# A change to a kernel

A Trainium2 kernel in raw Bass for eight cores. Each change is traced through the code before it is run; then its result is given, and at the end why.

## The inputs

From the reference program:

~~~python
D_MODEL = 2048
BATCH = 16
SEQ = 2048
DEPTH = 1
DEC_BATCH = 32
DEC_SEQ = 16
PAST_LEN = 2048
CHUNK = 64
Q_BLOCK = 128
HEAD_DIM = 128
SB_HEADS = 8
RET_HEADS = 8
SB_WIDTH = SB_HEADS * HEAD_DIM
RET_WIDTH = RET_HEADS * HEAD_DIM
MIX_WIDTH = SB_WIDTH + RET_WIDTH
IN_WIDTH = 4 * SB_WIDTH + 4 * RET_WIDTH
ROPE_BASE = 10000.0
EPS = 1e-6
def setup_inputs(seed: int = 0) -> dict:
    key = jax.random.key(seed)
    ks = jax.random.split(key, 11)
    f32 = jnp.float32
    nrm = jax.random.normal
    return {
        "x_prompt": nrm(ks[0], (BATCH, SEQ, D_MODEL), f32),
        "x_sample": nrm(ks[1], (DEC_BATCH, DEC_SEQ, D_MODEL), f32),
        "cache_sb_k": nrm(ks[2], (DEPTH, DEC_BATCH, PAST_LEN, SB_HEADS, HEAD_DIM), f32),
        "cache_sb_v": nrm(ks[3], (DEPTH, DEC_BATCH, PAST_LEN, SB_HEADS, HEAD_DIM), f32),
        "state_ret": nrm(ks[4], (DEPTH, DEC_BATCH, RET_HEADS, HEAD_DIM, HEAD_DIM), f32),
        "norm_pre": 1.0 + 0.05 * nrm(ks[5], (DEPTH, D_MODEL), f32),
        "w_in": nrm(ks[6], (DEPTH, D_MODEL, IN_WIDTH), f32) * (D_MODEL ** -0.5),
        "sb_head_norm": 1.0 + 0.05 * nrm(ks[7], (DEPTH, SB_WIDTH), f32),
        "ret_head_norm": 1.0 + 0.05 * nrm(ks[8], (DEPTH, RET_WIDTH), f32),
        "w_out": nrm(ks[9], (DEPTH, MIX_WIDTH, D_MODEL), f32) * (MIX_WIDTH ** -0.5),
        "norm_post": 1.0 + 0.05 * nrm(ks[10], (DEPTH, D_MODEL), f32),
    }
~~~

## The kernel

This version passes the check below. Parts that the changes do not touch are left out, as marked.

~~~python
import numpy as np
import concourse.bass as bass
import concourse.mybir as mybir
from concourse.bass_utils import run_bass_kernel_spmd
F32 = mybir.dt.float32
BF16 = mybir.dt.bfloat16
AF = mybir.ActivationFunctionType
ALU = mybir.AluOpType
D = 2048
NDC = 16
T = 2048
NTT = 16
NS = 64
TS = T + NS
HD = 128
NH = 8
EPS = 1e-6
QSCALE = HD ** -0.5
CB_IDENT, CB_NTRI, CB_NONES, CB_MASK, CB_ONESD, CB_SMASK, CB_SNTRI = 0, 128, 256, 384, 512, 640, 704
CB_W = 768
CF_DM, CF_DSM, CF_DW, CF_DR, CF_DWS, CF_DRS, CF_MSK = 0, 1024, 1536, 1544, 1552, 1560, 1568
CF_W = 1572
def _consts():
    p = np.arange(128)[:, None].astype(np.float64)
    f = np.arange(128)[None, :].astype(np.float64)
    cb = np.zeros((128, CB_W), np.float32)
    cb[:, CB_IDENT:CB_IDENT + 128] = (p == f)
    cb[:, CB_NTRI:CB_NTRI + 128] = -1.0 * (p >= f)
    cb[:, CB_NONES:CB_NONES + 128] = -1.0
    cb[:, CB_MASK:CB_MASK + 128] = (p < f)
    cb[:, CB_ONESD:CB_ONESD + 128] = 1.0 / 128.0
    p64 = np.arange(64)[:, None]
    f64 = np.arange(64)[None, :]
    same = (p64 // 16) == (f64 // 16)
    cb[:64, CB_SMASK:CB_SMASK + 64] = same & ((p64 % 16) < (f64 % 16))
    cb[:64, CB_SNTRI:CB_SNTRI + 64] = -1.0 * (same & (p64 >= f64))
    cf = np.zeros((128, CF_W), np.float32)
    lg = np.log(1.0 - 2.0 ** (-5.0 - np.arange(NH, dtype=np.float64)))
    for h in range(NH):
        j = np.arange(128)[:, None]
        i = np.arange(128)[None, :]
        samechunk = (j // 64) == (i // 64)
        earlier = (j // 64) < (i // 64)
        m = np.where(samechunk, np.exp(lg[h] * np.abs(i - j)), np.where(earlier, np.exp(lg[h] * (i - j)), 0.0))
        cf[:, CF_DM + h * 128:CF_DM + (h + 1) * 128] = m
        ms = np.where(same, np.exp(lg[h] * np.abs((f64 % 16) - (p64 % 16))), 0.0)
        cf[:64, CF_DSM + h * 64:CF_DSM + (h + 1) * 64] = ms
        cf[:, CF_DW + h] = np.exp(lg[h] * (127.0 - np.arange(128)))
        cf[:, CF_DR + h] = np.exp(lg[h] * (np.arange(128) + 1.0))
        cf[:64, CF_DWS + h] = np.exp(lg[h] * (15.0 - (np.arange(64) % 16)))
        cf[:64, CF_DRS + h] = np.exp(lg[h] * ((np.arange(64) % 16) + 1.0))
    for s in range(4):
        cf[:64, CF_MSK + s] = (np.arange(64) // 16 == s)
    half = 64
    inv = (10000.0 ** (-np.arange(half, dtype=np.float32) / half)).astype(np.float32)
    rope = np.zeros((NTT + 1, 128, 256), np.float32)
    for tt in range(NTT + 1):
        if tt < NTT:
            pos = (tt * 128 + np.arange(128)).astype(np.float32)
        else:
            pos = (T + (np.arange(128) % 16)).astype(np.float32)
        ang = (pos[:, None] * inv[None, :]).astype(np.float32)
        c = np.cos(ang.astype(np.float64))
        s = np.sin(ang.astype(np.float64))
        rope[tt, :, 0:64] = c
        rope[tt, :, 64:128] = c * QSCALE
        rope[tt, :, 128:192] = s
        rope[tt, :, 192:256] = s * QSCALE
    gam = np.exp(lg)
    return cb, cf, rope, gam
GAM = _consts()[3]
A_RING = (range(3), range(2))
class Arena:
    def __init__(self, nc, nbytes):
        self.t = nc.alloc_sbuf_tensor("arena", [128, nbytes // 4], F32)
        self.off = 0
        self.total = nbytes
    def alloc(self, free_shape, dtype):
        esz = 2 if dtype == BF16 else 4
        n = 1
        for s in free_shape:
            n *= s
        nb = (n * esz + 31) // 32 * 32
        assert self.off + nb <= self.total, f"arena overflow {self.off}+{nb}>{self.total}"
        ap = self.t[:, self.off // 4:(self.off + nb) // 4]
        self.off += nb
        if dtype == BF16:
            ap = ap.bitcast(BF16)
        ap = ap[:, 0:n]
        if len(free_shape) == 2:
            ap = ap.rearrange("p (a b) -> p a b", a=free_shape[0])
        elif len(free_shape) == 3:
            ap = ap.rearrange("p (a b c) -> p a b c", a=free_shape[0], b=free_shape[1])
        return ap
class Waiter:
    def __init__(self, h):
        self.h = h
        self.met = {}
    def wait_ge(self, sem, n):
        if n > self.met.get(sem.name, 0):
            self.h.wait_ge(sem, n)
            self.met[sem.name] = n
RET_QUOTA = ({0: 0, 1: 2, 2: 5, 3: 9}, {0: 0, 1: 2, 4: 3, 2: 5, 3: 7})
def geom(I, j):
    jj = j - 4 * I
    return (128 * jj if jj > 0 else 0), jj >= 0, 128 * jj
def schedule():
    cnt = {}
    steps = []
    emit = steps.append
    def up(name, by=1):
        cnt[name] = cnt.get(name, 0) + by
        return cnt[name]
    def at(name):
        return cnt.get(name, 0)
    queue = []
    slot_of, use_of = {}, {}
    pieces = []
    def load_next(slot, after):
        if queue:
            key = queue.pop(0)
            slot_of[key] = slot
            if key[0] == "wo":
                wpieces(len(pieces))
                emit(("woload", key[1], key[2], slot, after))
            else:
                use_of[key] = up(f"wuse{slot}")
                for c in (1, 2, 0, 3):
                    pieces.append(("wload", key[0], key[2], slot, after, c))
                if after is None:
                    wpieces(4)
    def wpieces(k=1):
        for _ in range(k):
            if pieces:
                emit(pieces.pop(0))
    def wkey(key):
        return slot_of[key], use_of[key]
    pend = []
    def flush():
        while pend:
            tick()
    gate_n = [0]
    def group():
        n = up("proj")
        if pend and n >= gate_n[0] + 2:
            flush()
        return n
    def gate_steps(s):
        flush()
        gate_n[0] = s[2]
        emit(s + (1,))
        pend.extend([None, s + (2,), s + (3,), s + (4,)])
    def tick():
        if pend:
            s = pend.pop(0)
            if s is not None:
                emit(s)
    def pull(gen):
        c = next(gen, None)
        tick()
        return c
    def drain(gen):
        while pull(gen) is not None:
            pass
        flush()
# ... lines 166 to 242 left out
    def skt(h, s):
        si = h * 4 + s
        for p in range(4):
            t = up("ktr")
            emit(("skt", si, p, t, sz_at.get(si - 1, 0), at("trk")))
            yield 0.23, True
        kts_at[si] = t
        if si + 2 < 32:
            emit(("cache", "k", si + 2, t))
    sz_at = {}
    def retention(seq):
        ntiles = NTT + seq
        todo = [(h, tt) for h in range(NH) for tt in range(ntiles)]
        info = {}
        later = []
        def next_later():
            s = later.pop(0)
            if s[0] == "dms":
                s = s + (group(),)
                for j in range(3):
                    later[j] = later[j] + s[-1:]
                emit(s)
                s = later.pop(0)
            emit(s)
        base = at("k")
        nst = len(todo)
        def sc_step(i):
            if 0 <= i - 2 < nst:
                d = info[i - 2]
                emit(("sc", d["h"], d["tt"], d["k"], at("outk"), at("U")))
        def dec_step(i):
            if 0 <= i - 1 < nst:
                d = info[i - 1]
                d["dec"] = up("dec" if d["tt"] < NTT else "sdec")
                emit(("dec", d["h"], d["tt"], d["k"], d["dec"], at("S4")))
        def out_step(i):
# ... lines 279 to 283 left out
            if tt < NTT:
                U = up("U")
# ... lines 286 to 308 left out
        cnt["k"] = base + nst
        gate_at = {}
        mask_k = {}
        Sb = {}
        if seq:
            emit(("e_end",))
        emit(("rope", todo[0][1], base + 1, 0))
        for i in range(nst + 2):
            if 0 <= i - 2 < nst:
                d = info[i - 2]
                cnt["trk"] = d["k"]
                emit(("tr", d["tt"], d["k"], d["dec"], at("ktr")))
                yield 0.17, True
            if i < nst:
                h, tt = todo[i]
                k = base + i + 1
                key = ("ret", seq, h)
                n = group()
                info[i] = d = dict(h=h, tt=tt, k=k, n=n)
                if i + 1 < nst:
                    emit(("rope", todo[i + 1][1], k + 1, info[i - 1]["n"] if i else 0))
                if tt == 0:
                    emit(("masks", h, mask_k.get(h - 2, base)))
                if tt == ntiles - 1:
                    mask_k[h] = k
                if seq and tt == 6:
                    emit(("sin", h, at("S4")))
# ... lines 336 to 382 left out
    def run_attention(seq, ret, blocks_order, pre):
        sbs = [(h, I) for h in range(NH) for I in blocks_order(h)]
        for i, (h, I) in enumerate(sbs):
# ... lines 386 to 406 left out
        def z(b):
            I, j, n = b["I"], b["j"], b["n"]
            if I < 4:
                b["diag"] = geom(I, j)[1]
                if b["diag"]:
                    b["nm"] = up("mask")
                emit(("z", b["h"], I, j, n, q_at[b["i"]], kt_at[seq, b["h"], j // 4], b["i"]))
                emit(("exp", I, j, n, b.get("nm", 0), r_read.get(n - 2, 0)))
            elif j == "new":
                b["diag"] = True
                b["nm"] = up("mask")
                emit(("z0", n, q_at[b["i"]], kt_at[seq, b["h"], 4], b["i"], b["h"]))
                emit(("exp0", n, b["nm"], r_read.get(n - 2, 0), b["h"]))
            else:
                b["diag"] = False
                si = b["h"] * 4 + j
                sz_at[si] = n
                emit(("zs", si, n, kts_at[si], b["i"]))
                emit(("exps", si, n))
        r_read = {}
        def cum(b):
            I, j, n = b["I"], b["j"], b["n"]
            if I < 4:
                if b["first"]:
                    emit(("rz", n))
                emit(("cum", I, j, n, b["first"], b["last"], b["diag"], b.get("nm", 0), at("r")))
                if not b["last"]:
                    r_read[n] = up("r")
            elif j == "new":
                emit(("cum0", n, b["nm"]))
            else:
                emit(("cums", b["h"] * 4 + j, n))
        def am(b):
            if b["diag"]:
                emit(("am", b["I"], b["j"], b["n"]) if b["I"] < 4 else ("am0", b["n"]))
        def av(b):
            I, j, n = b["I"], b["j"], b["n"]
            if I < 4:
                emit(("av", b["h"], I, j, n, b["m"], b["diag"], b.get("nm", 0), b["first"], b["last"], kv_at[seq, b["h"], j // 4]))
            elif j == "new":
                emit(("av0", n, b["m"], b["nm"], kv_at[seq, b["h"], 4], b["h"]))
            else:
                si = b["h"] * 4 + j
                emit(("avs", si, n, b["m"], b["last"]))
                if si + 2 < 32:
                    emit(("cache", "v", si + 2, n))
            cnt["blk_av"] = n
            if b["last"]:
                w = 512 if I < 4 else NS
                m = b["m"]
                while cdef:
                    ep()
                emit(("oev", m, n, w))
                cdef.append(None)
                cdef.append(("sq", m, w))
                cdef.append(None)
                cdef.append(("ms", m, w))
                cdef.append(("ep1a", m, w))
                cdef.append(("ep1b", m, w))
                cdef.append(("ep2", m, seq, b["h"], I, gc_at[b["i"]], b["i"]))
        ms_at = {}
        def ep():
            s = cdef.pop(0)
            if s is None:
                return
            if s[0] == "ms":
                ms_at[s[1]] = group()
            if s[0] in ("ms", "ep1a", "ep1b", "ep2"):
                s = s + (ms_at[s[1]],)
            emit(s)
            if s[0] == "ms":
                ep()
            if s[0] == "ep2":
                up("ep")
        def rt(us):
            while us > 0:
                c = pull(ret)
                if c is None:
                    return
                us -= c[0]
        def finish(gen, cur):
            us = 0.0
            while cur[0]:
                c = pull(gen)
                us += c[0] if c else 0.0
                if c is None or c[1]:
                    cur[0] = None
            return us
# ... lines 495 to 498 left out
        for si, (h, I) in enumerate(sbs):
# ... lines 500 to 504 left out
            A = pre(inproj(seq, nxt[0], nxt[1])) if nxt else iter(())
# ... lines 506 to 508 left out
            L = len(blks)
# ... lines 510 to 512 left out
            for bi, b in enumerate(blks):
                nb = blks[bi + 1] if bi + 1 < L else (plans[si + 1][0] if nxt else None)
                sk = skt(h, bi + 1) if I == 4 and bi + 1 <= 3 else None
                for seg, share in enumerate((0.4, 0.7, 1.0)):
# ... lines 517 to 550 left out
                    if seg == 0:
                        if bi == L - 1 and A_live:
                            if cur[0] == "B":
                                doneB += finish(ret, cur)
                            drain(A)
                            A_live = False
                            cur[0] = None
                        wpieces()
                        if nb is not None:
                            z(nb)
                    if seg == 1:
                        cum(b)
                        if prev is not None:
                            av(prev)
                    if seg == 2:
                        am(b)
                    if cdef:
                        ep()
                if sk is not None:
                    drain(sk)
                prev = b
            debt[0] = cb_ - doneB
        finish(ret, cur)
        av(prev)
        rt(3.0)
        wpieces(len(pieces))
        while cdef:
            ep()
            rt(2.0)
    def out_projection(seq, mixed):
        ntiles = NTT + seq
        emit(("estart", seq, at("blk"), at("attn"), at("k"), at("ktr"), at("proj")))
        for tt in range(ntiles):
            A = norm_tile(1, tt) if mixed else iter(())
            w = 128 if tt < NTT else NS
            if tt == 0:
                emit(("exload", seq, tt, at("e") + 1))
            next(A, None)
            e = up("e")
            for c in range(4):
                emit(("emm", seq, tt, c, e))
                if c in (1, 2):
                    next(A, None)
            if tt + 2 < ntiles:
                emit(("yload", seq, tt + 2))
            emit(("merge", seq, tt, e))
            if tt + 1 < ntiles:
                emit(("exload", seq, tt + 1, e + 1))
        if mixed:
            drain(norm_tile(1, NTT))
    def plain(gen):
        return gen
# ... lines 603 to 612 left out
    todo = [norm_tile(0, tt) for tt in range(NTT)]
    def norms(k):
        for _ in range(k):
            if todo:
                yield from todo.pop(0)
    drain(norms(2))
    def first_block(gen):
        units = 0
        for c in gen:
            yield c
            units += c[1]
            if c[1] and units in (1, 4, 5):
                drain(norms(2))
            if c[1] and units == 1:
                load_next(1, ("norm", 0, 3))
                load_next(2, ("norm", 0, 7))
    def with_norms(gen):
        if len(todo) == NTT - 2:
            return first_block(gen)
        if not todo:
            return gen
        return mix(gen, norms(4))
    def mix(gen, other):
        acc = 0.0
        for c in gen:
            yield c
            acc += c[0]
            while c[1] and acc > 1.7:
                acc -= 1.7
                if next(other, None) is not None:
                    tick()
        for _ in other:
            tick()
    ret0 = retention(0)
    run_attention(0, ret0, lambda h: (0, 1, 2, 3), with_norms)
    emit(("yload", 0, 0))
    emit(("yload", 0, 1))
    drain(ret0)
    out_projection(0, True)
    for slot in (slot_of["wo", 0, 0], slot_of["wo", 0, 1]):
        load_next(slot, ("e", 4 * at("e")))
    wpieces(len(pieces))
    emit(("s_start",))
    for si in range(2):
        emit(("cache", "k", si, 0))
        emit(("cache", "v", si, 0))
    ret1 = retention(1)
    run_attention(1, ret1, lambda h: (0, 1, 4, 2, 3) if h else (0, 1, 2, 4, 3), plain)
    emit(("yload", 1, 0))
    emit(("yload", 1, 1))
    drain(ret1)
    out_projection(1, False)
    return steps
def build():
    nc = bass.Bass("TRN2", target_bir_lowering=False)
    def di(n, s):
        return nc.dram_tensor(n, s, F32, kind="ExternalInput").ap()
    def do(n, s):
        return nc.dram_tensor(n, s, F32, kind="ExternalOutput").ap()
    xp, xs = di("xp", [2, T, D]), di("xs", [NS, D])
    ck, cv = di("ck", [4, T, NH * HD]), di("cv", [4, T, NH * HD])
    sr = di("sr", [4, NH, HD, HD])
    w_in, w_out = di("w_in", [D, 8192]), di("w_out", [D, D])
    g1T_d, gsb_d, gr_d = di("g1T", [128, NDC]), di("gsb", [128, NH]), di("gr", [128, NH])
    gpost_d = di("gpost", [128, D])
    cb_d, cf_d, rope_d = di("cb", [128, CB_W]), di("cf", [128, CF_W]), di("rope", [NTT + 1, 128, 256])
    yp, ys = do("yp", [2, T, D]), do("ys", [NS, D])
    kp, vp = do("kp", [2, T, NH * HD]), do("vp", [2, T, NH * HD])
    spo = do("spo", [2, NH, HD, HD])
    ks, vs = do("ks", [NS, NH * HD]), do("vs", [NS, NH * HD])
    ss = do("ss", [4, NH, HD, HD])
    ytd = nc.dram_tensor("ytd", [2, NTT + 1, 128, NDC, 128], BF16, kind="Internal").ap()
# ... lines 685 to 687 left out
    def S(name):
        if name not in sem:
            sem[name] = nc.alloc_semaphore(name)
        return sem[name]
    ar = Arena(nc, (nc.sbuf_bytes_remaining // 32) * 32 - 384)
# ... lines 693 to 697 left out
    ar.off = xy
# ... lines 699 to 701 left out
    ar.off = xy
    KC = [ar.alloc([NTT, HD], BF16) for _ in range(2)]
    VC = [ar.alloc([NTT, HD], BF16) for _ in range(2)]
# ... lines 705 to 708 left out
    RN = ar.alloc([NS], BF16)
# ... lines 710 to 715 left out
    ar.off = end
    cb = ar.alloc([CB_W], BF16)
    cf = ar.alloc([CF_W - 1536], F32)
    gains = ar.alloc([NDC + 2 * NH], F32)
    astat = [ar.alloc([8], F32) for _ in range(2)]
    estat = ar.alloc([16], F32)
    cfd = [ar.alloc([128 + NS], F32) for _ in range(2)]
    tg = ar.alloc([512], F32)
    c_at = ar.off
    qTb = [ar.alloc([512], BF16) for _ in range(2)]
    csg = [ar.alloc([512], BF16) for _ in range(3)]
    kT123 = [ar.alloc([512], BF16) for _ in range(3)]
    V123 = [ar.alloc([4, HD], BF16) for _ in range(3)]
    kTb = [[ar.alloc([512], BF16)] + kT123 for _ in range(2)]
    Vhb = [[ar.alloc([4, HD], BF16)] + V123 for _ in range(2)]
    ce = ar.alloc([512], F32)
    csp = [ar.alloc([512], BF16) for _ in range(2)]
    ca = [ar.alloc([512], BF16) for _ in range(2)]
    cR = ar.alloc([512], BF16)
    csq = ar.alloc([512], BF16)
    crr = ar.alloc([512], F32)
    cstage = [ar.alloc([2, 256], F32) for _ in range(2)]
    kbf = ar.alloc([4, HD], BF16)
    ctf = ar.alloc([512], F32)
    yst = ar.alloc([512], BF16)
    c_end = ar.off
    ar.off = c_at
    ax[1] = [ar.alloc([D], F32) for _ in range(2)]
    axn[1] = [ar.alloc([D], BF16) for _ in range(2)]
    yin = [ar.alloc([NDC, 128], BF16) for _ in range(2)]
    assert ar.off <= c_end, (ar.off, c_end)
    ar.off = c_end
    d_at = ar.off
    dsg = [ar.alloc([512], BF16) for _ in range(3)]
    dtf = ar.alloc([512], F32)
    dsq = ar.alloc([512], BF16)
# ... lines 752 to 756 left out
    qd = [ar.alloc([HD], BF16) for _ in range(4)]
    kd = [ar.alloc([HD], BF16) for _ in range(5)]
    qkT = [ar.alloc([3 * HD], BF16) for _ in range(3)]
    scm = [ar.alloc([HD], BF16) for _ in range(3)]
    S32 = [ar.alloc([HD], F32) for _ in range(2)]
    Sbf = [ar.alloc([HD], BF16) for _ in range(2)]
    rt = [ar.alloc([2, 2, 64], F32) for _ in range(2)]
    d_end = ar.off
    ar.off = d_at
    gp = ar.alloc([D], F32)
    ex = [ar.alloc([512], F32) for _ in range(4)]
    etf = [ar.alloc([512], F32) for _ in range(2)]
    ejunk = ar.alloc([512], BF16)
    assert ar.off <= d_end, (ar.off, d_end)
    ar.off = d_at
    cbf = ar.alloc([CB_W], F32)
    pb = [nc.alloc_psum_tensor(f"pb{i}", [128, 512], F32)[:] for i in range(8)]
    PB = [pb[3], pb[4], pb[7]]
    EB = [pb[0], pb[1], pb[2], pb[5], pb[6]]
# ... lines 776 to 789 left out
    def proj(n):
        return PB[(n - 1) % 3]
    def proj_inc(n):
        return S(f"pd{(n - 1) % 3}")
    def proj_done(n):
        return (S(f"pd{(n - 1) % 3}"), (n - 1) // 3 + 1) if n > 0 else (S("pd0"), 0)
    def free_inc(n):
        return S(f"pf{(n - 1) % 3}")
# ... lines 798 to 803 left out
        elif s[0] in ("norm", "kvmm", "skvmm", "fmmm", "qkv", "gate", "souts"):
# ... lines 805 to 809 left out
    def proj_free(n):
        name, count = freed[max(n, 0)]
        return S(name), count
    def w_ready(ws, c):
        return S(f"w{ws[0]}{c}"), 16 * ws[1]
# ... lines 815 to 820 left out
    csg_n, dsg_n, xn_at, ms_prev, dms_prev, oe_at, u_at, un_at, sin_o = {}, {}, {}, {}, {}, {}, {}, {}, {0: 0}
# ... lines 822 to 824 left out
    n_U, n_dep, n_ep, n_blk = [0, 0], [0, 0], [0, 0], [0, 0]
# ... lines 826 to 828 left out
        kind = s[0]
# ... lines 830 to 865 left out
    def toks(tb):
        return (T, NS) if tb == 4 else (tb * 512, 512)
    def pe_program():
# ... lines 869 to 872 left out
        def h_ready(tiles):
            for tt in tiles:
                for n in ht[tt]:
                    pe.wait_ge(*proj_free(n))
        for s in steps:
# ... lines 878 to 984 left out
            elif kind == "cums":
                _, si, n = s
                sl = si % 4
                Z = pb[n % 2][:, 0:256]
# ... lines 989 to 1083 left out
            elif kind == "souts":
                _, h, k, n, un, sn, e = s
                O = ob[k % 2]
# ... lines 1087 to 1129 left out
    def act_program():
        act = Waiter(nc.scalar)
        af = nc.scalar.activation
        act.wait_ge(S("consts"), 80)
        for s in steps:
            kind = s[0]
            if kind == "nrm":
                _, seq, tt, a = s
                w = 128 if tt < NTT else NS
                R = len(A_RING[seq])
# ... lines 1140 to 1174 left out
            elif kind in ("exp", "exp0", "exps"):
# ... lines 1176 to 1187 left out
                act.wait_ge(S("sp_done"), n - 1)
                af(out=e_, in_=src, func=AF.Exp, bias=0.0).then_inc(S("e_done"), 1)
                act.wait_ge(S("e_done"), n)
                act.wait_ge(S("cum_done"), n - 2)
                act.wait_ge(S("R_done"), r2)
                if kind == "exps":
                    act.wait_ge(S("Rb_done"), si - 1)
                af(out=sp, in_=e_, func=AF.Ln, bias=1.0).then_inc(S("sp_done"), 1)
            elif kind in ("cum", "cum0", "cums"):
                if kind == "cum":
# ... lines 1198 to 1203 left out
                else:
                    n = s[2]
                    dst, src = ca[n % 2][:, 0:256], pb[n % 2][:, 0:256]
                act.wait_ge(S("cum_done"), n)
                act.wait_ge(S("av_done"), n - 2)
                af(out=dst, in_=src, func=AF.Exp, bias=0.0).then_inc(S("a_done"), 1)
            elif kind == "ep1a":
                _, m, w, n = s
                act.wait_ge(*proj_done(n))
                act.wait_ge(S("ep_done"), m - 1)
                af(out=crr[:, 0:w], in_=proj(n)[:, 0:w], func=AF.Ln, bias=EPS).then_inc(S("ln_done"), 1)
            elif kind == "ep1b":
                _, m, w, n = s
                act.wait_ge(S("ln_done"), m)
                af(out=crr[:, 0:w], in_=crr[:, 0:w], func=AF.Exp, scale=-0.5, bias=0.0).then_inc(S("rr_done"), 1)
            elif kind == "sin":
                _, h, sn = s
# ... lines 1221 to 1223 left out
            elif kind == "tr":
                _, tt, k, dn, t = s
                w = 128 if tt < NTT else NS
                act.wait_ge(S("tr_done"), k)
                act.wait_ge(S("o_done"), k - 3)
                nc.scalar.copy(out=qkT[k % 3][:, 0:3 * w], in_=trb[:, 0:3 * w]).then_inc(S("qkT_done"), 1)
            elif kind == "dep1a":
                _, w, e, n = s
                act.wait_ge(*proj_done(n))
                act.wait_ge(S("dep_done"), e - 1)
                af(out=drr[:, 0:w], in_=proj(n)[:, 0:w], func=AF.Ln, bias=EPS).then_inc(S("dln_done"), 1)
            elif kind == "dep1b":
                _, w, e, n = s
                act.wait_ge(S("dln_done"), e)
                af(out=drr[:, 0:w], in_=drr[:, 0:w], func=AF.Exp, scale=-0.5, bias=0.0).then_inc(S("drr_done"), 1)
            elif kind == "yload" and s[2] >= 2:
                _, seq, tt = s
                e = tt + 1 + seq * NTT
                w = 128 if tt < NTT else NS
                act.wait_ge(S("ys"), 16 * n_ep[seq])
                act.wait_ge(S("ds"), 16 * n_dep[seq])
                act.wait_ge(S("e_mm"), 4 * (e - 2))
                nc.scalar.dma_start(out=yin[(e - 1) % 2][:, :, 0:w], in_=ytd[seq, tt, :, :, 0:w]).then_inc(S(f"yi{e % 2}"), 16)
            elif kind == "estart":
                act.wait_ge(S("dep_done"), n_dep[s[1]])
# ... lines 1249 to 1273 left out
    def dve_program():
# ... lines 1275 to 1278 left out
        for s in steps:
# ... lines 1280 to 1382 left out
            elif kind == "oev":
                _, m, n, w = s
                dve.wait_ge(S("av_done"), n)
                dve.wait_ge(S("ep_done"), m - 1)
                v_.tensor_copy(out=ctf[:, 0:w], in_=pb[2][:, 0:w]).then_inc(S("O_out"), 1)
            elif kind == "ep2":
                _, m, seq, h, I, gn, i_, n = s
                w = toks(I)[1]
                dve.wait_ge(S("rr_done"), m)
                dve.wait_ge(S("sq_done"), m)
                dve.wait_ge(S("O_out"), m)
                v_.tensor_tensor(out=ctf[:, 0:w], in0=ctf[:, 0:w], in1=crr[:, 0:w], op=ALU.mult).then_inc(S("ctf2"), 1)
                dve.wait_ge(S("ctf2"), m)
                dve.wait_ge(*proj_free(csg_n[gn]))
                dve.wait_ge(S("ys"), 16 * (m - 1))
                v_.scalar_tensor_tensor(out=yst[:, 0:w], in0=ctf[:, 0:w], scalar=gsb[:, h:h + 1], in1=csg[i_ % 3][:, 0:w],
                                        op0=ALU.mult, op1=ALU.mult).then_inc(S("ep_done"), 1)
            elif kind == "rot":
                _, h, tt, k, n = s
                w = 128 if tt < NTT else NS
                X = proj(n)[0:w, 0:256].rearrange("p (a b c) -> p a b c", a=2, b=2)
                r4 = ra[0:w].rearrange("p (u t) b c -> p u t b c", u=2)
                dve.wait_ge(*proj_done(n))
                dve.wait_ge(S("u_done"), u_at.get(k - 5, 0))
                dve.wait_ge(*proj_done(un_at.get(k - 5, 0)))
                v_.tensor_copy(out=vt[k % 5][0:w], in_=proj(n)[0:w, 256:384])
                dve.wait_ge(S(f"rt{k % 2}"), 16 * ((k + 1) // 2))
                dve.wait_ge(S("qk_done"), k - 1)
                for u in range(2):
                    i = v_.tensor_tensor(out=r4[:, u], in0=X[:, :, u, :].unsqueeze(1).broadcast_to([w, 2, 2, 64]),
                                         in1=rt[k % 2][0:w], op=ALU.mult)
                i.then_inc(free_inc(n), 1)
            elif kind == "dg" and s[-1] == 4:
                _, b, n, gt, _ = s
                w = toks(b)[1]
                dve.wait_ge(S("dg"), 3 * gt)
                v_.tensor_tensor(out=dsg[gt % 3][:, 0:w], in0=proj(n)[:, 0:w], in1=tg[:, 0:w], op=ALU.mult).then_inc(free_inc(n), 1)
            elif kind == "sc":
                _, h, tt, k, ok, U = s
# ... lines 1422 to 1425 left out
                dve.wait_ge(S("o_done"), k - 3)
                v_.tensor_tensor(out=scm[k % 3][0:w, 0:w], in0=scb[0:w, 0:w], in1=m_, op=ALU.mult).then_inc(S("scm_done"), 1)
            elif kind == "out":
                _, seq, h, tt, k, n, U, sbr, so, e = s
                Sd = S32[h % 2]
                dve.wait_ge(S("u_done"), U)
                dve.wait_ge(S("dsq_done"), e)
                dve.wait_ge(S("dep_done"), e)
                v_.tensor_copy(out=dtf[:, tt % 4 * 128:(tt % 4 + 1) * 128], in_=ob[k % 2]).then_inc(S("oe_done"), 1)
                if tt == 0:
                    if so >= 2:
# ... lines 1437 to 1449 left out
                v_.tensor_copy(out=dtf[:, 0:NS], in_=ob[k % 2][:, 0:NS]).then_inc(S("oe_done"), 1)
# ... lines 1451 to 1496 left out
    def pool_program():
        pool = Waiter(nc.gpsimd)
        g_ = nc.gpsimd
        def used(after):
            if after is None:
                return
            if after[0] == "proj":
                pool.wait_ge(*proj_done(after[1]))
            elif after[0] == "norm":
                pool.wait_ge(*proj_done(xn_at[0, after[2]]))
            else:
                pool.wait_ge(S("e_mm"), after[1])
        for s in steps:
# ... lines 1510 to 1535 left out
            elif kind == "dec":
                _, h, tt, k, dn, sn = s
                if tt < NTT:
                    q = qk[k % 4]
                    pool.wait_ge(S("qk_done"), k)
                    pool.wait_ge(S("tr_done"), k - 4)
                    pool.wait_ge(S("u_done"), u_at.get(k - 5, 0))
                    g_.tensor_scalar(out=qd[k % 4], in0=q[:, 0, :], scalar1=cf[:, dr + h:dr + h + 1], scalar2=None, op0=ALU.mult)
                    g_.tensor_scalar(out=kd[k % 5], in0=q[:, 1, :], scalar1=cf[:, dw + h:dw + h + 1], scalar2=None, op0=ALU.mult
                                     ).then_inc(S("dec_done"), 1)
                else:
                    q = qk[k % 4][0:NS]
                    pool.wait_ge(S("qk_done"), k)
                    pool.wait_ge(S("tr_done"), k - 4)
                    pool.wait_ge(*proj_done(un_at.get(k - NTT - 1, 0)))
                    g_.tensor_scalar(out=qd[k % 4][0:NS], in0=q[:, 0, :], scalar1=cf[0:NS, drs + h:drs + h + 1], scalar2=None,
                                     op0=ALU.mult)
# ... lines 1553 to 1556 left out
            elif kind == "out":
                _, seq, h, tt, k, n, U, sbr, so, e = s
                if tt < NTT - 1:
                    pool.wait_ge(S("S_done"), U)
                    pool.wait_ge(S("o_done"), k)
                    g_.tensor_copy(out=Sbf[tt % 2], in_=S32[h % 2]).then_inc(S("Sbf_done"), 1)
            elif kind == "sq":
                _, m, w = s
                pool.wait_ge(S("O_out"), m)
                pool.wait_ge(*proj_done(ms_prev.get(m, 0)))
                g_.tensor_tensor(out=csq[:, 0:w], in0=ctf[:, 0:w], in1=ctf[:, 0:w], op=ALU.mult).then_inc(S("sq_done"), 1)
            elif kind == "dsq":
                _, w, e, k = s
                pool.wait_ge(S("oe_done"), k)
                pool.wait_ge(*proj_done(dms_prev.get(e, 0)))
                g_.tensor_tensor(out=dsq[:, 0:w], in0=dtf[:, 0:w], in1=dtf[:, 0:w], op=ALU.mult).then_inc(S("dsq_done"), 1)
            elif kind == "s_start":
                pool.wait_ge(S("e_mm"), n_E0)
            elif kind == "e_end":
                pool.wait_ge(S("e_add"), n_E0)
                for c in range(4):
                    pool.wait_ge(S(f"yo{c}"), 16 * NTT)
            elif kind == "cache":
                _, what, si, ev = s
                sl, h = si % 4, si // 4
                if what == "k":
                    pool.wait_ge(S("ktr_done"), ev)
                    src, dst, name = ck, KC, "kc"
                else:
                    pool.wait_ge(S("av_done"), ev)
                    src, dst, name = cv, VC, "vc"
                g_.dma_start(out=dst[si % 2], in_=src[sl, :, h * 128:(h + 1) * 128].rearrange("(j p) d -> p j d", p=128)
# ... lines 1589 to 1598 left out
    def sp_program():
        sp = Waiter(nc.sync)
        dma = nc.sync.dma_start
        out_n = {}
        def stored(name):
            out_n[name] = out_n.get(name, 0) + 16
            return S(name)
        for s in steps:
            kind = s[0]
            if kind == "xload":
                _, seq, tt = s
                R = len(A_RING[seq])
# ... lines 1611 to 1656 left out
            elif kind == "dep2":
# ... lines 1658 to 1662 left out
                else:
                    dma(out=ytd[seq, NTT, :, NH + h, 0:NS], in_=dyst[:, 0:NS]).then_inc(stored("ds"), 16)
            elif kind == "masks":
                _, h, k = s
                sp.wait_ge(S("scm_done"), k)
                dma(out=cfd[h % 2][:, 0:128], in_=cf_d[:, CF_DM + h * 128:CF_DM + (h + 1) * 128]).then_inc(S(f"masks{h % 2}"), 16)
                dma(out=cfd[h % 2][:, 128:128 + NS], in_=cf_d[:, CF_DSM + h * NS:CF_DSM + (h + 1) * NS]).then_inc(S(f"masks{h % 2}"), 16)
            elif kind == "sin":
                _, h, sn = s
                sp.wait_ge(S("snew"), 16 * h)
                dma(out=Sin32, in_=sr[:, h].rearrange("s d e -> d s e")).then_inc(S("sin"), 16)
            elif kind == "rope":
                _, tt, k, n = s
                sp.wait_ge(S("cb_ready"), 1)
                sp.wait_ge(*proj_free(n))
                dma(out=rt[k % 2], in_=rope_d[tt].rearrange("p (a b c) -> p a b c", a=2, b=2)).then_inc(S(f"rt{k % 2}"), 16)
            elif kind == "out":
                _, seq, h, tt, k, n, U, sbr, so, e = s
                if tt == NTT - 1:
                    sp.wait_ge(S("S_done"), U)
                    dma(out=spo[seq, h], in_=S32[h % 2]).then_inc(stored(f"so{h % 2}"), 16)
            elif kind == "souts":
                _, h, k, n, un, sn, e = s
                sp.wait_ge(*proj_free(un))
                dma(out=ss[:, h].rearrange("s d e -> d s e"), in_=Sin32).then_inc(stored("snew"), 16)
            elif kind == "estart":
                _, seq, n, m, k, t, pn = s
                sp.wait_ge(S("dep_done"), n_dep[seq])
                for name in ("so0", "so1", "ds") + (("snew",) if seq else ()):
                    sp.wait_ge(S(name), out_n[name])
                sp.wait_ge(S("S_done"), n_U[seq])
                dma(out=gp, in_=gpost_d).then_inc(S("gp"), 16)
            elif kind == "yload" and s[2] < 2:
                _, seq, tt = s
                e = tt + 1 + seq * NTT
                if tt == 0:
                    sp.wait_ge(S("cum_done"), n_blk[seq])
                    sp.wait_ge(S("ep_done"), n_ep[seq])
                    for name in ("stage0", "stage1"):
                        sp.wait_ge(S(name), out_n[name])
                for name in ("ys", "ds"):
                    sp.wait_ge(S(name), out_n[name])
                dma(out=yin[(e - 1) % 2], in_=ytd[seq, tt]).then_inc(S(f"y{tt}"), 16)
            elif kind == "exload":
                _, seq, tt, e = s
                for c in range(4):
                    if e > 1:
                        sp.wait_ge(S(f"yo{c}"), 16 * (e - 1))
                    if tt < NTT:
                        dma(out=ex[c], in_=xp[seq, tt * 128:(tt + 1) * 128, c * 512:(c + 1) * 512]).then_inc(S(f"xe{c}"), 16)
                    else:
                        dma(out=ex[c][0:NS], in_=xs[:, c * 512:(c + 1) * 512]).then_inc(S(f"xe{c}"), 16)
            elif kind == "e_end":
                for c in range(4):
                    sp.wait_ge(S(f"yo{c}"), 16 * NTT)
            elif kind == "merge":
                _, seq, tt, e = s
                for c in range(4):
                    sp.wait_ge(S("e_add"), 4 * e - 3 + c)
                    if tt < NTT:
                        dma(out=yp[seq, tt * 128:(tt + 1) * 128, c * 512:(c + 1) * 512], in_=ex[c]).then_inc(stored(f"yo{c}"), 16)
                    else:
                        dma(out=ys[:, c * 512:(c + 1) * 512], in_=ex[c][0:NS]).then_inc(stored(f"yo{c}"), 16)
# ... lines 1726 to 1735 left out
_CACHE = {}
def _get_prog():
    if "nc" not in _CACHE:
        _CACHE["nc"] = build()
    return _CACHE["nc"]
def make_in_maps(x_prompt, x_sample, cache_sb_k, cache_sb_v, state_ret, norm_pre, w_in, sb_head_norm,
                 ret_head_norm, w_out, norm_post, cores):
    cb, cf, rope, _ = _consts()
# ... lines 1744 to 1762 left out
def assemble(results, ncores):
    yp = np.concatenate([r["yp"] for r in results], axis=0)
    ys = np.concatenate([r["ys"].reshape(4, 16, D) for r in results], axis=0)
    kp = np.concatenate([r["kp"].reshape(2, T, NH, HD) for r in results], axis=0)[None]
    vp = np.concatenate([r["vp"].reshape(2, T, NH, HD) for r in results], axis=0)[None]
    spo = np.concatenate([r["spo"] for r in results], axis=0)[None]
    ks = np.concatenate([r["ks"].reshape(4, 16, NH, HD) for r in results], axis=0)[None]
    vs = np.concatenate([r["vs"].reshape(4, 16, NH, HD) for r in results], axis=0)[None]
    ss = np.concatenate([r["ss"] for r in results], axis=0)[None]
    return (yp, ys, kp, vp, spo, ks, vs, ss)
def kernel(x_prompt, x_sample, cache_sb_k, cache_sb_v, state_ret, norm_pre, w_in, sb_head_norm,
           ret_head_norm, w_out, norm_post):
    args = [np.asarray(a) for a in (x_prompt, x_sample, cache_sb_k, cache_sb_v, state_ret, norm_pre, w_in,
                                    sb_head_norm, ret_head_norm, w_out, norm_post)]
    nc = _get_prog()
    cores = list(range(8))
    maps = make_in_maps(*args, cores)
    res = run_bass_kernel_spmd(nc, maps, core_ids=cores)
    outs = assemble(res.results, 8)
    return tuple(np.ascontiguousarray(o, dtype=np.float32) for o in outs)
~~~

## The check

Each version is built for the chip and then run in the instruction-level simulator with its race detector on. The run must end, and the outputs must be finite and agree with the reference within bounds. A version can fail by a data race, a semaphore race, a deadlock, NaN or inf, wrong values, a read of memory that it has not written, or a refusal by the build. The simulator fills memory that was never written with NaN and refuses most reads of bytes that still belong to an earlier tile.

## Change 1, to the kernel above

~~~diff
--- before.py
+++ after.py
@@ -42,18 +42,18 @@
         samechunk = (j // 64) == (i // 64)
         earlier = (j // 64) < (i // 64)
         m = np.where(samechunk, np.exp(lg[h] * np.abs(i - j)), np.where(earlier, np.exp(lg[h] * (i - j)), 0.0))
-        cf[:, CF_DM + h * 128:CF_DM + (h + 1) * 128] = m
+        cf[:, CF_DM + h * 128:CF_DM + (h + 1) * 128] = m * QSCALE
         ms = np.where(same, np.exp(lg[h] * np.abs((f64 % 16) - (p64 % 16))), 0.0)
-        cf[:64, CF_DSM + h * 64:CF_DSM + (h + 1) * 64] = ms
-        cf[:, CF_DW + h] = np.exp(lg[h] * (127.0 - np.arange(128)))
+        cf[:64, CF_DSM + h * 64:CF_DSM + (h + 1) * 64] = ms * QSCALE
+        cf[:, CF_DW + h] = QSCALE * np.exp(lg[h] * (127.0 - np.arange(128)))
         cf[:, CF_DR + h] = np.exp(lg[h] * (np.arange(128) + 1.0))
-        cf[:64, CF_DWS + h] = np.exp(lg[h] * (15.0 - (np.arange(64) % 16)))
+        cf[:64, CF_DWS + h] = QSCALE * np.exp(lg[h] * (15.0 - (np.arange(64) % 16)))
         cf[:64, CF_DRS + h] = np.exp(lg[h] * ((np.arange(64) % 16) + 1.0))
     for s in range(4):
         cf[:64, CF_MSK + s] = (np.arange(64) // 16 == s)
     half = 64
     inv = (10000.0 ** (-np.arange(half, dtype=np.float32) / half)).astype(np.float32)
-    rope = np.zeros((NTT + 1, 128, 256), np.float32)
+    rope = np.zeros((NTT + 1, 128, 128), np.float32)
     for tt in range(NTT + 1):
         if tt < NTT:
             pos = (tt * 128 + np.arange(128)).astype(np.float32)
@@ -63,9 +63,7 @@
         c = np.cos(ang.astype(np.float64))
         s = np.sin(ang.astype(np.float64))
         rope[tt, :, 0:64] = c
-        rope[tt, :, 64:128] = c * QSCALE
-        rope[tt, :, 128:192] = s
-        rope[tt, :, 192:256] = s * QSCALE
+        rope[tt, :, 64:128] = s
     gam = np.exp(lg)
     return cb, cf, rope, gam
 GAM = _consts()[3]
@@ -312,7 +310,8 @@
         Sb = {}
         if seq:
             emit(("e_end",))
-        emit(("rope", todo[0][1], base + 1, 0))
+        for j in range(3):
+            emit(("rope", todo[j][1], base + 1 + j, 0))
         for i in range(nst + 2):
             if 0 <= i - 2 < nst:
                 d = info[i - 2]
@@ -325,8 +324,8 @@
                 key = ("ret", seq, h)
                 n = group()
                 info[i] = d = dict(h=h, tt=tt, k=k, n=n)
-                if i + 1 < nst:
-                    emit(("rope", todo[i + 1][1], k + 1, info[i - 1]["n"] if i else 0))
+                if i + 3 < nst:
+                    emit(("rope", todo[i + 3][1], k + 3, info[i - 1]["n"] if i else 0))
                 if tt == 0:
                     emit(("masks", h, mask_k.get(h - 2, base)))
                 if tt == ntiles - 1:
@@ -555,7 +554,8 @@
                             drain(A)
                             A_live = False
                             cur[0] = None
-                        wpieces()
+                        if b["n"] % 3 == 0:
+                            wpieces()
                         if nb is not None:
                             z(nb)
                     if seg == 1:
@@ -564,6 +564,8 @@
                             av(prev)
                     if seg == 2:
                         am(b)
+                        if (h, I) == (NH - 1, 3) and bi in (10, 12):
+                            emit(("yload", seq, bi // 2 - 5, at("blk_av"), at("ktr")))
                     if cdef:
                         ep()
                 if sk is not None:
@@ -573,7 +575,6 @@
         finish(ret, cur)
         av(prev)
         rt(3.0)
-        wpieces(len(pieces))
         while cdef:
             ep()
             rt(2.0)
@@ -625,7 +626,6 @@
                 drain(norms(2))
             if c[1] and units == 1:
                 load_next(1, ("norm", 0, 3))
-                load_next(2, ("norm", 0, 7))
     def with_norms(gen):
         if len(todo) == NTT - 2:
             return first_block(gen)
@@ -643,11 +643,12 @@
                     tick()
         for _ in other:
             tick()
+        if not todo:
+            load_next(2, ("norm", 0, NTT - 1))
     ret0 = retention(0)
     run_attention(0, ret0, lambda h: (0, 1, 2, 3), with_norms)
-    emit(("yload", 0, 0))
-    emit(("yload", 0, 1))
     drain(ret0)
+    wpieces(len(pieces))
     out_projection(0, True)
     for slot in (slot_of["wo", 0, 0], slot_of["wo", 0, 1]):
         load_next(slot, ("e", 4 * at("e")))
@@ -658,8 +659,6 @@
         emit(("cache", "v", si, 0))
     ret1 = retention(1)
     run_attention(1, ret1, lambda h: (0, 1, 4, 2, 3) if h else (0, 1, 2, 4, 3), plain)
-    emit(("yload", 1, 0))
-    emit(("yload", 1, 1))
     drain(ret1)
     out_projection(1, False)
     return steps
@@ -675,7 +674,7 @@
     w_in, w_out = di("w_in", [D, 8192]), di("w_out", [D, D])
     g1T_d, gsb_d, gr_d = di("g1T", [128, NDC]), di("gsb", [128, NH]), di("gr", [128, NH])
     gpost_d = di("gpost", [128, D])
-    cb_d, cf_d, rope_d = di("cb", [128, CB_W]), di("cf", [128, CF_W]), di("rope", [NTT + 1, 128, 256])
+    cb_d, cf_d, rope_d = di("cb", [128, CB_W]), di("cf", [128, CF_W]), di("rope", [NTT + 1, 128, 128])
     yp, ys = do("yp", [2, T, D]), do("ys", [NS, D])
     kp, vp = do("kp", [2, T, NH * HD]), do("vp", [2, T, NH * HD])
     spo = do("spo", [2, NH, HD, HD])
@@ -722,27 +721,29 @@
     cfd = [ar.alloc([128 + NS], F32) for _ in range(2)]
     tg = ar.alloc([512], F32)
     c_at = ar.off
-    qTb = [ar.alloc([512], BF16) for _ in range(2)]
+    cstage = [ar.alloc([2, 256], F32) for _ in range(2)]
+    kbf = ar.alloc([4, HD], BF16)
+    qTb = [ar.alloc([512], BF16)]
+    kTb, Vhb = [[ar.alloc([512], BF16)]], [[ar.alloc([4, HD], BF16)]]
+    qTb.append(ar.alloc([512], BF16))
     csg = [ar.alloc([512], BF16) for _ in range(3)]
     kT123 = [ar.alloc([512], BF16) for _ in range(3)]
     V123 = [ar.alloc([4, HD], BF16) for _ in range(3)]
-    kTb = [[ar.alloc([512], BF16)] + kT123 for _ in range(2)]
-    Vhb = [[ar.alloc([4, HD], BF16)] + V123 for _ in range(2)]
+    kTb = [kTb[0] + kT123, [ar.alloc([512], BF16)] + kT123]
+    Vhb = [Vhb[0] + V123, [ar.alloc([4, HD], BF16)] + V123]
     ce = ar.alloc([512], F32)
     csp = [ar.alloc([512], BF16) for _ in range(2)]
     ca = [ar.alloc([512], BF16) for _ in range(2)]
     cR = ar.alloc([512], BF16)
     csq = ar.alloc([512], BF16)
     crr = ar.alloc([512], F32)
-    cstage = [ar.alloc([2, 256], F32) for _ in range(2)]
-    kbf = ar.alloc([4, HD], BF16)
     ctf = ar.alloc([512], F32)
     yst = ar.alloc([512], BF16)
     c_end = ar.off
     ar.off = c_at
+    yin = [ar.alloc([NDC, 128], BF16) for _ in range(2)]
     ax[1] = [ar.alloc([D], F32) for _ in range(2)]
     axn[1] = [ar.alloc([D], BF16) for _ in range(2)]
-    yin = [ar.alloc([NDC, 128], BF16) for _ in range(2)]
     assert ar.off <= c_end, (ar.off, c_end)
     ar.off = c_end
     d_at = ar.off
@@ -760,7 +761,7 @@
     scm = [ar.alloc([HD], BF16) for _ in range(3)]
     S32 = [ar.alloc([HD], F32) for _ in range(2)]
     Sbf = [ar.alloc([HD], BF16) for _ in range(2)]
-    rt = [ar.alloc([2, 2, 64], F32) for _ in range(2)]
+    rt = [ar.alloc([2, 64], F32) for _ in range(4)]
     d_end = ar.off
     ar.off = d_at
     gp = ar.alloc([D], F32)
@@ -1207,6 +1208,11 @@
                 act.wait_ge(S("cum_done"), n)
                 act.wait_ge(S("av_done"), n - 2)
                 af(out=dst, in_=src, func=AF.Exp, bias=0.0).then_inc(S("a_done"), 1)
+            elif kind == "sq":
+                _, m, w = s
+                act.wait_ge(S("O_out"), m)
+                act.wait_ge(*proj_done(ms_prev.get(m, 0)))
+                af(out=csq[:, 0:w], in_=ctf[:, 0:w], func=AF.Square, bias=0.0).then_inc(S("sq_done"), 1)
             elif kind == "ep1a":
                 _, m, w, n = s
                 act.wait_ge(*proj_done(n))
@@ -1227,6 +1233,11 @@
                 act.wait_ge(S("tr_done"), k)
                 act.wait_ge(S("o_done"), k - 3)
                 nc.scalar.copy(out=qkT[k % 3][:, 0:3 * w], in_=trb[:, 0:3 * w]).then_inc(S("qkT_done"), 1)
+            elif kind == "dsq":
+                _, w, e, k = s
+                act.wait_ge(S("oe_done"), k)
+                act.wait_ge(*proj_done(dms_prev.get(e, 0)))
+                af(out=dsq[:, 0:w], in_=dtf[:, 0:w], func=AF.Square, bias=0.0).then_inc(S("dsq_done"), 1)
             elif kind == "dep1a":
                 _, w, e, n = s
                 act.wait_ge(*proj_done(n))
@@ -1406,11 +1417,11 @@
                 dve.wait_ge(S("u_done"), u_at.get(k - 5, 0))
                 dve.wait_ge(*proj_done(un_at.get(k - 5, 0)))
                 v_.tensor_copy(out=vt[k % 5][0:w], in_=proj(n)[0:w, 256:384])
-                dve.wait_ge(S(f"rt{k % 2}"), 16 * ((k + 1) // 2))
+                dve.wait_ge(S(f"rt{k % 4}"), 16 * ((k + 3) // 4))
                 dve.wait_ge(S("qk_done"), k - 1)
                 for u in range(2):
                     i = v_.tensor_tensor(out=r4[:, u], in0=X[:, :, u, :].unsqueeze(1).broadcast_to([w, 2, 2, 64]),
-                                         in1=rt[k % 2][0:w], op=ALU.mult)
+                                         in1=rt[k % 4][0:w].unsqueeze(2).broadcast_to([w, 2, 2, 64]), op=ALU.mult)
                 i.then_inc(free_inc(n), 1)
             elif kind == "dg" and s[-1] == 4:
                 _, b, n, gt, _ = s
@@ -1560,16 +1571,6 @@
                     pool.wait_ge(S("S_done"), U)
                     pool.wait_ge(S("o_done"), k)
                     g_.tensor_copy(out=Sbf[tt % 2], in_=S32[h % 2]).then_inc(S("Sbf_done"), 1)
-            elif kind == "sq":
-                _, m, w = s
-                pool.wait_ge(S("O_out"), m)
-                pool.wait_ge(*proj_done(ms_prev.get(m, 0)))
-                g_.tensor_tensor(out=csq[:, 0:w], in0=ctf[:, 0:w], in1=ctf[:, 0:w], op=ALU.mult).then_inc(S("sq_done"), 1)
-            elif kind == "dsq":
-                _, w, e, k = s
-                pool.wait_ge(S("oe_done"), k)
-                pool.wait_ge(*proj_done(dms_prev.get(e, 0)))
-                g_.tensor_tensor(out=dsq[:, 0:w], in0=dtf[:, 0:w], in1=dtf[:, 0:w], op=ALU.mult).then_inc(S("dsq_done"), 1)
             elif kind == "s_start":
                 pool.wait_ge(S("e_mm"), n_E0)
             elif kind == "e_end":
@@ -1675,7 +1676,7 @@
                 _, tt, k, n = s
                 sp.wait_ge(S("cb_ready"), 1)
                 sp.wait_ge(*proj_free(n))
-                dma(out=rt[k % 2], in_=rope_d[tt].rearrange("p (a b c) -> p a b c", a=2, b=2)).then_inc(S(f"rt{k % 2}"), 16)
+                dma(out=rt[k % 4], in_=rope_d[tt].rearrange("p (a c) -> p a c", a=2)).then_inc(S(f"rt{k % 4}"), 16)
             elif kind == "out":
                 _, seq, h, tt, k, n, U, sbr, so, e = s
                 if tt == NTT - 1:
@@ -1693,13 +1694,12 @@
                 sp.wait_ge(S("S_done"), n_U[seq])
                 dma(out=gp, in_=gpost_d).then_inc(S("gp"), 16)
             elif kind == "yload" and s[2] < 2:
-                _, seq, tt = s
+                _, seq, tt, nav, t = s
                 e = tt + 1 + seq * NTT
-                if tt == 0:
-                    sp.wait_ge(S("cum_done"), n_blk[seq])
-                    sp.wait_ge(S("ep_done"), n_ep[seq])
-                    for name in ("stage0", "stage1"):
-                        sp.wait_ge(S(name), out_n[name])
+                sp.wait_ge(S("av_done"), s[3])
+                sp.wait_ge(S("ktr_done"), s[4])
+                for name in ("stage0", "stage1"):
+                    sp.wait_ge(S(name), out_n[name])
                 for name in ("ys", "ds"):
                     sp.wait_ge(S(name), out_n[name])
                 dma(out=yin[(e - 1) % 2], in_=ytd[seq, tt]).then_inc(S(f"y{tt}"), 16)
~~~

### Trace

1. The hunks in order.
 - `_consts`: QSCALE leaves the rope table and enters CF_DM, CF_DSM, CF_DW and CF_DWS. Rope rows go from 256 to 128 columns.
 - `retention`: three ropes are issued up front, then k+3 instead of k+1.
 - `run_attention`: `wpieces()` runs only when `b["n"] % 3 == 0`. Two `yload` steps are emitted inside (7,3) at bi 10 and 12. The final `wpieces(len(pieces))` goes.
 - `first_block`/`mix`: the load of slot 2 moves to the end of the last `mix`. A flush follows `drain(ret0)`, and the old yloads go.
 - Arena: cstage, kbf, qTb[0], kTb[0][0] and Vhb[0][0] come first in C, and `yin` is aliased first. `rt` becomes four [2,64] tiles.
 - `sq` and `dsq` move from GpSimd to ScalarE as Square.
 - DVE `rot` and SP `rope` use k % 4. SP `yload` waits on av_done, ktr_done, the stage semaphores, ys and ds.

2. Does the scale reach every use of the retention k? Old rope, read as (a b c), has a = cos/sin and b = q/k, with QSCALE on b=1 only. Now k is unscaled. Scores go through `scm = scb * m_`, with m from CF_DM or CF_DSM, both scaled. Each k product gets the factor once. The lines consuming kd are partly left out, but dec is the only printed writer. Closed.

3. Rot operand: `rt[k % 4][0:w].unsqueeze(2).broadcast_to([w, 2, 2, 64])`. rt is [w,2,64], giving [w,2,1,64] and then step 0 over q/k. Position (t,b,c) therefore reads cos for t=0 and sin for t=1, for both q and k. in0 in PSUM has the same rank; one PSUM input and one SBUF input fit the Trainium skill's PSUM page, which allows one tensor input from PSUM. The rope DMA "p (a c)" with a=2 fills 128 floats. Bytes: 4×512 = 2048, as 2×1024 before. Closed.

4. Rope ring. base=0: up-front k=1,2,3 go to slots 1,2,3; i=0 issues k=4 to slot 0. i=1 issues k=5 to slot 1, waiting on the free of info[0], k=1: the same slot. In the middle, i=50 (k=51) issues k=54 to slot 2 after the free of k=50, slot 2. Last: i=124 issues k=128, since 127 < 128. Wait values: k=1 gives 16*(4//4)=16; k=4 gives 16*(7//4)=16; k=5 gives 32. The free increment is on the last reader, `i.then_inc(free_inc(n), 1)`, after its rt wait, so two loads never share a semaphore in flight. For seq 1, base=128: k=129 lands on slot 1 with count 16*33, and rt1 had 32 loads. Its early loads follow `e_end`, where SP waits all yo. Closed.

5. Does the moved `yin` overwrite live data? Offsets from c_at: cstage 0–4096, kbf to 5120, qTb[0] to 6144, kTb[0][0] to 7168, Vhb[0][0] to 8192. yin is 2×4096, so it covers exactly these. (7,3) is i=31 in seq 0 and i=39 in seq 1; both are odd, so if q is indexed i%2 it uses qTb[1], and head 7 the odd k/V sets; those index lines are left out. At bi 10, seg 2, `blk_av` is the block of bi 9, since `av(prev)` ran in seg 1. PE completes matmuls in program order, so av_done of that block covers every z and av of (7,2) and head 6. kbf is read by transposes covered by ktr_done; cstage by stores covered by stage0 and stage1. No next inproj exists after (7,3) to refill them. Closed as far as printed.

6. Is ytd[seq, 0] and [seq, 1] complete when read? Attention columns come from I=0, whose (7,0) epilogue lies blocks back. Retention columns need head 7's first group of four tiles: step 116 of 128 in seq 0. There are 40 blocks a head, so bi 10 of (7,3) is about block 314 of 320, near 98% against 91%. In seq 1 it is about 123 of 136. The exact pace is in left-out lines; the margin is several tiles. The wait on `out_n["ds"]` covers only stores already issued, so this rests on the pace.

7. The old yload made SP wait `cum_done n_blk` and `ep_done n_ep` before the later loads into ax[1]. What replaces it? ax[1] now spans 8192–24576 (qTb[1], csg, kT123, V123, kTb[1][0], Vhb[1][0], ce, csp), and axn[1] spans 24576–32768 (ca, cR, csq, crr, ctf). 'ys' is in SP's own `out_n`, so SP issues the yst stores and needs the last ep_done to do so. That ep2 waits O_out, which follows the final av_done, and PE order covers cum and z. Those stores are emitted before `out_projection`. C ends at 33792 bytes; the alias ends at 32768, and the assert holds.

8. Seq 1 writes to qTb[0], kTb[0][0], Vhb[0][0] over old yin[1]: these are evacuations of projections, or for kTb[0][0] of transposes, issued on PE after the last emm of seq 0, so proj_done, or ktr_done for kTb[0][0], orders them behind its yin reads. Closed.

9. `sq` on ScalarE: waits O_out m; oev waits av_done n and ep_done m-1, all from earlier steps, since `while cdef: ep()` empties the queue before oev. ms waits sq_done; ep2 waits sq_done before overwriting ctf. csq reuse waits on ms_prev. `dsq` waits oe_done, and DVE 'out' waits dsq_done. ScalarE reads fp32 SBUF and writes bf16, legal; the Trainium skill's ScalarE page lists Square among the functions. In seq 1 dsq's bytes alias gp; oe_done comes from DVE behind rot's rope load, which SP issued after e_end. Closed.

10. Weight pieces. Can PE wait for a piece emitted after GpSimd work that waits on PE? Slot 1's four pieces now fall at n=3,6,9,12 instead of 1..4; (0,2)'s projection ends by n=12, so slot 2's fall at 15,18,21,24. Projection (1,0) runs from n=25: ready if slot 2 holds head 1. Steady state: four pieces take 12 of 40 blocks, enough when a slot frees a third of a head early. The weak place is the first retention head. If slot 1 holds it and its third tile is emitted before n=9, GpSimd would meet `dec` waiting `qk_done` ahead of the wload that PE awaits. The queue order and the A/B pacing (517 to 550) are left out, so this stays possible but unshown.

11. Removed flush: in seq 0 the rest is flushed after `drain(ret0)`; "woload" still flushes first. In seq 1 pieces needed by heads are emitted well before the end at 12 blocks per key. Closed.

12. No certain fault appears. The riskiest new access is the early yin load, closed by `sp.wait_ge(S("av_done"), s[3])` with the ktr and stage waits. Residual risks are the first retention weights (deadlock) and ytd's retention columns (race or stale data). The forecast is a pass.

Verdict before the run: it passes the check (chance of passing: 70 in 100).

### Result

The version deadlocked.

~~~text
DeadlockException: Deadlock detected!
simulate(): machine quiescent with 5 timeline(s) still parked — deadlock:
  Core 0: PL waits for DVE, DVE waits for ACT, ACT waits for PE, PE waits for PL.
  Core 0: PL is stuck at I-47660 (EventSemaphore, just before kernel.py:1545): pf2 (Sem110) is 10 and must be >= 11. DVE I-37152 (TensorTensor, kernel.py:1423) would add 1, but comes 6 instructions after I-37146, where DVE is stuck; 225 more instructions would add to it.
  Core 0: DVE is stuck at I-37146 (EventSemaphore, just before kernel.py:1350): sp_done (Sem129) is 5 and must be >= 6. ACT I-27027 (Activation, kernel.py:1196) would add 1, but comes 4 instructions after I-27023, where ACT is stuck; 674 more instructions would add to it.
  Core 0: ACT is stuck at I-27023 (EventSemaphore, just before kernel.py:1190): z_done (Sem117) is 5 and must be >= 6. PE I-537 (Matmult, kernel.py:951) would add 1, but comes 13 instructions after I-524, where PE is stuck; 674 more instructions would add to it.
  Core 0: PE is stuck at I-524 (EventSemaphore, just after kernel.py:1003): w10 (Sem124) is 0 and must be >= 16. PL I-47670 (DMACopy, kernel.py:1526) would add 16, but comes 10 instructions after I-47660, where PL is stuck; 9 more instructions would add to it.
  Core 0: SP is stuck at I-51517 (EventSemaphore, just before kernel.py:1641): pf0 (Sem102) is 11 and must be >= 12. DVE I-37177 (TensorCopy, kernel.py:1316) would add 1, but comes 31 instructions after I-37146, where DVE is stuck; 217 more instructions would add to it.
~~~

## Trying a fix

Step 10 found this as a possibility. Its missing `wload` is the `w10` piece that PE awaits. GpSimd's stop ahead of it is `pf2`, a free count raised by DVE's `rot`. `z_done` is 5, so the third piece must precede block 5, as it did before `b["n"] % 3 == 0`.

~~~diff
--- before.py
+++ after.py
@@ -555,5 +555,5 @@
                             A_live = False
                             cur[0] = None
-                        if b["n"] % 3 == 0:
+                        if b["n"] <= 4 or b["n"] % 3 == 0:
                             wpieces()
                         if nb is not None:
~~~

Slot 1's four pieces fall at blocks 1 to 4 again, before the first retention tiles, which `RET_QUOTA` places in superblock 1. Slot 2's pieces start no later than block 15 and end by 21, before the projections from block 25. Later heads keep 12 blocks per key. The hidden risks are the early `yin` load, whose `ytd` columns rest on the pace of retention, and left-out queue lines. These make a pass likely, not certain. Chance of passing: 76 in 100.

The patched version passed the check.

The pass confirms that the early emission of slot 1's pieces removes the deadlock; the patched version was not run on a chip. It cures the fault and gives up the thinning only in blocks 1 to 4. That the third piece "must precede block 5" was too strict. `z_done` at 5 only places PE's stop before block 6's `z`, which is emitted in block 5 after `wpieces()`. DVE reaches the `rot` that GpSimd awaits only after a wait for block 6, so the piece had to precede GpSimd's wait, not block 5. That `RET_QUOTA` starts retention in superblock 1 was a guess at left-out lines.

## Why change 1 failed

An engine stuck on a wait never reaches its later instructions, so a load that PE needs has to precede, in the issuing queue, every wait that depends on PE getting past that need. The passing kernel kept to this by calling `wpieces()` every block. A chip would hang too (not run): the Trainium skill's hang page lists unsatisfiable semaphore waits as a cause.

The trace in hindsight. Step 10 reached the place and stopped. It listed the blocks of slot 1's pieces and described GpSimd stalled ahead of the wload, then ended "possible but unshown", and step 12 forecast a pass.

The printed code allowed more. Retention has 16 tiles a head in seq 0, and the entries 0, 2, 5 and 9 of `RET_QUOTA` add up to 16. They suggest no tile in the first superblock and two in the second, which is blocks 5 to 12, so at an even pace the first tile falls due before n=9. Slot 2's load now waits for `if not todo:` at the end of a `mix`, so slot 1 was the likelier place for the first retention weights. Against that demand, moving the third piece from n=3 to n=9 was a strong warning, although the exact pace is in lines left out.

Step 10 named `dec` and `qk_done`. The wait that stopped GpSimd was on `rot`'s free count instead, likely in the rotation's own GpSimd part. Step 10's condition of a "third tile" also set the danger too late: `dec_step` takes `info[i - 1]`, so the first tile's `dec` already belongs to the iteration of the second tile.

The second risk, `ytd`'s retention columns in step 6, is unchanged in the patched version, and its run reported no fault there.

To carry over. When a change thins out the steps that issue weight loads, compare the block at which each piece is emitted with the block at which PE first needs it, and check whether the issuing queue has an earlier wait that depends on PE.
